# A change to a kernel

A Trainium2 kernel in raw Bass. Each change is traced through the code before it is run; then its result is given, and at the end why.

## The inputs

From the reference program:

~~~python
D_MODEL = 1024
BATCH = 1
SEQ = 256
DEPTH = 2
MIX_WIDTH = D_MODEL
SSD_HEADS = 8
SSD_HEAD_DIM = 64
SSD_INNER = SSD_HEADS * SSD_HEAD_DIM
SSD_GROUPS = 2
SSD_STATE = 128
SSD_CONV = 4
SSD_CHUNK = 256
SSD_XBC = SSD_INNER + 2 * SSD_GROUPS * SSD_STATE
SC_HEADS = 4
SC_HEAD_DIM = 64
SC_WIDTH = SC_HEADS * SC_HEAD_DIM
SC_CONV = 3
NSA_HEADS = 4
NSA_HEAD_DIM = 64
NSA_WIDTH = NSA_HEADS * NSA_HEAD_DIM
NSA_KV = NSA_HEAD_DIM
CMP_BLOCK = 32
CMP_STRIDE = 16
CMP_HIDDEN = 128
SEL_BLOCK = 64
SEL_TOPK = 16
SEL_LOCAL = 2
WINDOW = 512
Q_BLOCK = 128
ROPE_THETA = 10000.0
D_FF = 2752
FFN_CONV = 3
EPS = 1e-6
NEG = -1e30
FORCE = 1e9
IN_SIZES = (SSD_INNER, SSD_XBC, SSD_HEADS, SC_WIDTH, SC_WIDTH, SC_WIDTH, NSA_WIDTH,
            NSA_KV, NSA_KV, NSA_KV, NSA_KV, NSA_KV, NSA_KV, 3 * NSA_HEADS)
N_IN = sum(IN_SIZES)
GRID_W = 64
CTX_LEN = 256
N_MIXERS = 4
N_MOD = 9
D_FF_2 = 2816
ROPE_BASE = 10000.0
ROPE_DIM = 64
NEG_INF = -1e30
MLA_HEADS = 8
MLA_Q_RANK = 512
MLA_NOPE = 128
def setup_inputs(seed=0):
    out = dict(first_inputs(seed))
    for name, value in second_inputs(seed + 1).items():
        if name != "x":
            out[name + "_2"] = value
    return out
def setup_inputs(seed=0):
    import zlib
    import numpy as np
    out = dict(_drawn_inputs(seed))
    spreads = {}
    factors = {'ssd_d': 5.875,
     'ssd_norm_w': 3.509,
     'cmp_k_pos': 8.0,
     'cmp_v_pos': 8.0,
     'ffn_norm_w': 3.17,
     'ffn_conv_b': 3.16,
     'final_norm_w': 2.776,
     'mod_b_2': 2.872,
     'norm_g_2': 8.0,
     'final_norm_g_2': 2.802,
     'mla_q_norm_2': 8.0,
     'mla_kv_norm_2': 8.0,
     'swa_sink_2': 8.0}
    for name, (base, spread) in spreads.items():
        noise = np.random.default_rng([zlib.crc32(name.encode()), seed]).standard_normal(out[name].shape)
        drawn = base * np.exp(spread * noise) if base else spread * noise
        out[name] = jnp.asarray(drawn.astype(out[name].dtype))
    for name, factor in factors.items():
        out[name] = (out[name] * factor).astype(out[name].dtype)
    return out
~~~

## The kernel

This version passes the check below. Parts that the changes do not touch are left out, as marked.

~~~python
from contextlib import ExitStack
import concourse.bass as bass
import numpy as np
from concourse import mybir
F32 = mybir.dt.float32
F32R = mybir.dt.float32r
ALU = mybir.AluOpType
ACT = mybir.ActivationFunctionType
AXX = mybir.AxisListType.X
P = 128
DM = 1024
KD = DM // P
T = 256
# ... lines 14 to 22 left out
CMP_BLOCK, CMP_STRIDE, N_CMP = 32, 16, 15
# ... lines 24 to 30 left out
RAW = 4
HALVES = 2
PANEL = 2048
# ... lines 34 to 37 left out
MOD_PANELS = LAYERS * N_MOD * DM // MODW
# ... lines 39 to 41 left out
for _l in range(LAYERS):
    STAGES += [(f"l{_l}_in", 13, PANEL), (f"l{_l}_out", 4, PANEL), (f"l{_l}_up", FF1_TILES, PANEL),
# ... lines 44 to 50 left out
IN_ORDER = (0, 1, 3, 7, 8, 9, 10, 11, 12, 5, 6, 4)
IN_PANELS = len(IN_ORDER)
MIXED = (6, 4, 5, 0, 1, 2, 3, 7)
# ... lines 54 to 58 left out
SPLIT_AT = {}
for _name, _count, _ in STAGES:
    _order = IN_ORDER if _name.endswith("_in") else DOWN_ORDER if _name == "mla_down" else range(_count)
# ... lines 62 to 64 left out
    for _at in _split:
        SPLIT_AT[_at] = len(SPLIT_AT)
# ... lines 67 to 69 left out
for _name, _steps in ([("l0_down", [*range(0, 14, 2), 13, 15]), ("l1_in", IN_ORDER[5:8:2]), ("l1_out", range(1, 2)),
# ... lines 71 to 79 left out
IN_TWO_GOES = {("l1_in", IN_ORDER[7]), ("l1_out", 1)}
assert all(len(MOD_STEPS[at]) == 1 for at in IN_TWO_GOES)
WHOLE_AFTER = {}
for _l in range(LAYERS):
    WHOLE_AFTER[f"l{_l}_in", IN_ORDER[6]] = [(f"l{_l}_cmp", n) for n in range(2)]
STREAM = ([(name, count, width, True) for name, count, width in STAGES] + [("mod", MOD_PANELS, KD * MODW, False)]
          + [(f"l{l}_cmp", 2, PANEL, False) for l in range(LAYERS)] + [(f"mla_pair{p}", 2, PAIR_W, False) for p in range(4)])
def raws_of(name, n):
    return [(name, 1), (name, 2)] if name.endswith("_in") and n == 1 else [(name, n)]
_mods = {SPLIT_AT[at] + 2: chunks for at, chunks in MOD_STEPS.items()}
ORDER, RAW_AT = [], {}
for (_name, _n), _k in SPLIT_AT.items():
    ORDER += [(n, j, KD * P if n.endswith("_in") and j == 1 else WIDTH[n]) for n, j in raws_of(_name, _n)]
    ORDER += [(n, j, PANEL) for n, j in WHOLE_AFTER.get((_name, _n), ())]
    ORDER += [("mod", g, DM) for g in _mods.get(_k, ())]
# ... lines 95 to 102 left out
    out, at = {}, 0
# ... lines 104 to 107 left out
PARAMS, PARAM_W = table(
# ... lines 109 to 112 left out
    + [("final1", KD), ("cond", KD * 2), ("mod_norm", LAYERS * 3 * KD), ("mod_b", LAYERS * N_MOD * KD),
# ... lines 114 to 119 left out
        self.at = {}
    def take(self, name, n):
        base = self.at.get(name, 0)
        self.at[name] = base + n
# ... lines 124 to 131 left out
def raw_slot(name, n):
    return RAW_AT[name, n] % RAW
def landed_value(name, n):
    return RAW_AT[name, n] // RAW * 16 + 16
def half_used(name, n):
    blocks = (name.endswith("_in") and n == 2) or (name == "swa_qkv" and n in (4, 5)) or ff1_pair(name, n)
    return name.endswith("_in") and n == 1, blocks
def ff1_pair(name, n):
    return name in FF1_UP and n == FF1_TILES - 1
def landed_part(name, n, x):
    first, blocks = half_used(name, n)
    if blocks:
        return x[:, 0:PANEL].rearrange("p (t k c) -> p t k c", t=2, k=KD)[:, :, :, 0:64]
    return x[:, 0:KD * P if first else WIDTH[name]]
def split_part(name, n, x):
    first, blocks = half_used(name, n)
    at = KD * P if (name, n) == raws_of(name, 1)[-1] and name.endswith("_in") else 0
    if blocks:
        return x[:, at:at + KD * P].rearrange("p (k t c) -> p t k c", k=KD, t=2)
    return x[:, 0:KD * P if first else WIDTH[name]]
# ... lines 152 to 158 left out
def half_slot(name, n):
    return SPLIT_AT[name, n] % HALVES
def two_blocks(nc, xT, ctxT, params_d, consts_d, weights, out_d):
    ctx = ExitStack()
    with ctx:
        bytes_at = [nc.sbuf_base + 31 & ~31]
        def sb(name, shape, dt=F32, at=None):
            off = bytes_at[0] if at is None else at
            size = 4 * int(np.prod(shape[1:])) + 31 & ~31
            if at is None:
                bytes_at[0] += size
            assert off + size <= nc.sbuf_usable_end, name
            return nc.alloc_sbuf_tensor_at("sb_" + name, shape, dt, offset=off)
        sems = {}
        def S(name):
            if name not in sems:
                sems[name] = ctx.enter_context(nc.semaphore(name))
            return sems[name]
        raw = [sb(f"raw{s}", [P, PANEL]) for s in range(RAW)]
        w_hi = [sb(f"w_hi{s}", [P, PANEL], F32R) for s in range(HALVES)]
        w_lo = [sb(f"w_lo{s}", [P, PANEL], F32R) for s in range(HALVES)]
        res = sb("res", [P, KD, 2 * T])
        H = bytes_at[0]
        bytes_at[0] += 32768
        h_wide = [sb(f"h_{n}", [P, KD, 2 * T], F32R, at=H + 16384 * i) for i, n in enumerate(("hi", "lo"))]
        h_thin = [sb(f"hx_{n}", [P, KD, T], F32R, at=H + 8192 * i) for i, n in enumerate(("hi", "lo"))]
        raw_in = [sb(f"raw_{n}", [P, KD - 1, RAW_W], F32R, at=H + 16384 + 7232 * i) for i, n in enumerate(("hi", "lo"))]
        ropet = sb("ropet", [P, 2, 2 * T], at=H + 16384)
        cbT = sb("cbT", [P, GROUPS, 384], at=H + 20480)
        tpos = sb("tpos", [P, CMP_BLOCK * N_CMP + 20], at=H + 23552)
        tpos_of = tpos[:, 0:CMP_BLOCK * N_CMP].rearrange("p (c i n) -> p c i n", c=2, i=CMP_BLOCK // 2)
        kvr = sb("kvr", [P, T], at=H + 25600)
        kvv = sb("kvv", [P, T], at=H + 28672)
        sct = sb("sct", [P, 2, T], at=H + 26624)
# ... lines 193 to 202 left out
        cond = sb("cond", [P, 2, DM])
# ... lines 204 to 212 left out
        A = bytes_at[0]
        bytes_at[0] += 12288
        sbS = sb("sbS", [P, 2, 512], at=A)
        sbP = sb("sbP", [P, 2, 512], at=A + 4096)
        sbPT = sb("sbPT", [P, 2, 512], at=A + 8192)
        nP = sb("nP", [P, 2, 2, 512], at=A)
        nPT = sb("nPT", [P, 2, 512], at=A + 8192)
        decays = [sb(f"decays{i}", [P, 2, 384], at=H + at) for i, at in enumerate((16384, 29696))]
        latP = sb("latP", [P, 2, 2, 512], at=A)
        latPT = sb("latPT", [P, 2, 512], at=A + 8192)
        q_scale = sb("q_scale", [P, 3, 4])
        sil = sb("sil", [P, 2, 2 * T], at=A)
        prod = sb("prod", [P, 2 * T], at=A + 4096)
        ucv = sb("ucv", [P, 2, 2, 2 + T], at=A + 6144)
        products = sb("products", [P, DM], at=A + 6144)
        raw_end = [sb(f"raw_end_{n}", [P, RAW_W], F32R, at=A + 6144 + 2048 * i) for i, n in enumerate(("hi", "lo"))]
        cond_diag = sb("cond_diag", [P, 2, 512], at=A + 4096)
        cva = sb("cva", [P, 2, 2, T], at=H)
        raw_last = [sb(f"raw_last_{n}", [P, T], F32R, at=H + 4096 + 1024 * i) for i, n in enumerate(("hi", "lo"))]
        swS = sb("swS", [P, 2, 2, 512], at=A)
        swr = sb("swr", [P, 2, 2 * T], at=A)
        nPC = sb("nPC", [P, 2, 2, 16])
        hid_parts = sb("hid_parts", [P, P])
        pick = sb("pick", [P, 2, N_CMP])
# ... lines 237 to 241 left out
        hid = sb("hid", [P, 2, N_CMP])
        kc = sb("kc", [P, 2, N_CMP])
        vc = sb("vc", [N_CMP, 64])
        bank = [ctx.enter_context(nc.psum_tensor(f"bank{b}", [P, 512], F32)) for b in range(8)]
# ... lines 246 to 256 left out
        U, at = region(0, U_TILES, UW)
        xc, at = region(at, 8, T)
        xdt, at = region(at, 2, INNER)
        yss = U[:, 0:4, PAD:UW]
        nsa_y = U[:, 4:6, PAD:UW]
        krq, at = region(at, 4, T)
        tm, at = region(at, 2, TM)
        acsT, at = region(at, T)
        nPCT, at = region(at, 2, P)
        lat_hi = sb("lat_hi", [P, 6, 512], F32R, at=M)
        lat_lo = [sb(f"lat_lo{i}", [P, 3, 512], F32R, at=H + 16384 * i + 10240) for i in range(2)]
        key_rope, at = region(6 * 512, 512)
# ... lines 269 to 279 left out
        sq_q, at = region(KD * 2 * T, 8, T)
        sq_qrot, at = region(at, 8, T)
        sq_k, at = region(at, SWA_KV, 512)
        sq_v, at = region(at, 4, T)
# ... lines 284 to 309 left out
        def out_bank(m):
            return bank[(0, 2, 3, 4, 5, 6, 0, 2)[m]]
        def in_bank(j):
# ... lines 313 to 319 stand in the diff
        def swa_unit(u):
            return u // 2, u % 2, slice(u % 2 * P, (u % 2 + 1) * P), halves
        def streams(n):
# ... lines 323 to 325 left out
        def _(sp):
# ... lines 327 to 329 left out
            for k, (name, n, width) in enumerate(ORDER):
                if (name, n) == ("l0_in", 1):
                    sp.dma_start(params[:, :], params_d).then_inc(S("params_in"), 16)
                if (name, n) == ("l0_in", 2):
# ... lines 334 to 337 left out
                slot = raw_slot(name, n)
# ... lines 339 to 341 left out
                sp.dma_start(raw[slot][:, 0:width], src[:, 0:width]).then_inc(S(f"landed{slot}"), 16)
# ... lines 343 to 363 left out
        def _(pe):
# ... lines 365 to 377 left out
            def panel(name, n):
                pe.wait_ge(S("raw_free"), RAW_AT[raws_of(name, n)[-1]] + 1 + RAW)
                slot = half_slot(name, n)
                return w_hi[slot], w_lo[slot]
            def panel_part(name, n, k):
# ... lines 383 to 388 left out
                slot = half_slot(name, n)
                return w_hi[slot], w_lo[slot]
            def whole(name, n):
                slot = raw_slot(name, n)
                pe.wait_ge(S(f"landed{slot}"), landed_value(name, n))
                return raw[slot]
# ... lines 395 to 446 left out
            def first_panels(name, order, ready, sums, sums_at=4):
                ws = {}
                for s in order:
                    at = slice(s * T, (s + 1) * T)
                    for n in range(2):
# ... lines 452 to 461 left out
                        if s == order[1]:
                            last.then_inc(S("panels_used"), 1)
            def project_by_stream(name, ready):
# ... lines 465 to 467 left out
                for n in range(KD // 2):
                    w = panel(name, n)
                    for s, at in ((0, slice(0, T)), (1, slice(T, 2 * T))) if n == KD // 2 - 1 else ((0, slice(0, 2 * T)),):
                        for t in range(2):
# ... lines 472 to 484 left out
                            if n < KD // 2 - 1:
                                last.then_inc(S("panels_used" if t else "half_panel"), 1)
                            else:
                                last.then_inc(S("panels_used" if s and t else "part_done"), 1)
                return sums
            def down_by_stream(name, mid_base):
# ... lines 491 to 496 left out
                for m in range(KD):
# ... lines 498 to 504 left out
                    last.then_inc(S("panels_used" if m < KD - 2 else "part_done"), 1)
                for m in (KD - 2, KD - 1):
# ... lines 507 to 512 left out
                    last.then_inc(S("panels_used"), 1)
                return sums
            def project(name, N, ready):
                b = take("res_done", KD)
                h = h_of(N)
                for n in range(KD // 2):
                    w = panel(name, n)
                    for t in range(2):
# ... lines 521 to 528 left out
                        last.then_inc(S("panels_used" if t else "half_panel"), 1)
            def down(name, N, mid_base):
# ... lines 531 to 534 left out
                for n in range(KD * per):
# ... lines 536 to 547 left out
                    last.then_inc(S("panels_used"), 1)
            def up(name, count, N, sem, ready=None, first=0):
                b = take(sem, count)
                h = h_of(N)
                for n in range(first, count):
# ... lines 553 to 561 left out
                    last.then_inc(S("panels_used"), 1)
                return b
            def ffn1_raw(l):
# ... lines 565 to 570 left out
                for n in range(FF1_TILES):
# ... lines 572 to 585 left out
                    last.then_inc(S("panels_used"), 1)
            def ffn2_raw(name):
# ... lines 588 to 593 left out
                for n in range(FF2_TILES):
# ... lines 595 to 609 left out
                    last.then_inc(S("panels_used"), 1)
# ... lines 611 to 617 left out
            def mixers(l):
# ... lines 619 to 622 left out
                w = panel(L + "_in", 0)
# ... lines 624 to 628 left out
                last.then_inc(S("panels_used"), 1)
                held = {}
                def in_steps(a, b):
                    for i in range(a, b):
                        j, t, k = i // 16, i // 8 % 2, i % 8
                        if t == k == 0:
                            held[0] = panel(L + "_in", IN_ORDER[j])
                            if j >= 3:
                                pe.wait_ge(S("in_evac"), e + (j if j > 9 else j - 1))
                        last = mm3(in_bank(j)[:, t * T:(t + 1) * T], cols(held[0], (t * KD + k) * P),
                                   both(h, slice(None), k), k == 0, k == KD - 1)
                        if t and k == KD - 1:
                            last.then_inc(S("panels_used"), 1)
                in_steps(16, 56)
# ... lines 643 to 647 left out
                in_steps(56, 72)
# ... lines 649 to 660 left out
                in_steps(72, 96)
# ... lines 662 to 665 left out
                for i in range(CMP_BLOCK // 2):
                    for c in range(2):
                        rows, at = 64 * c + 32 * (i % 2), (16 * c + i) * N_CMP
# ... lines 669 to 671 left out
                def spread_condition(i):
                    if l == 0:
                        pe.wait_ge(S("cond_diag"), 4 * i + 4)
                        if i:
                            pe.wait_ge(S("cond_act"), i)
                        mm(bank[7][:, :], inv[1024][:, :], cond_diag[:, i % 2, :], True, True).then_inc(S("cond_spread"), 1)
                x, d, n0 = 8 * l, 4 * l, 4 * l
                def scores(u):
                    i, _, qs, W = nsa_unit(u)
                    if u == 0:
# ... lines 682 to 688 stand in the diff
                            mm(bank[2 + h2][:, r * W:(r + 1) * W], krq[rows, 2 + i, qs], krq[rows, r ^ h2, 0:W], True, True)
                    mm(compressed(u), krq[:, 2 + i, qs], kc[:, :, :].rearrange("p h n -> p (h n)"), True,
                       True).then_inc(S("nsa_scored"), 1)
                in_steps(96, 100)
                pe.wait_ge(S("hid_copied"), l + 1)
                mm(bank[6][:, P:P + 2 * N_CMP], hid_parts[:, :], pick[:, :, :].rearrange("p c n -> p (c n)"),
                   True, True).then_inc(S("hid_sum"), 1)
                in_steps(100, 108)
                pe.wait_ge(S("hid_ready"), l + 1)
                mm(bank[6][:, 160:160 + N_CMP], par(f"k_w2{l}"), hid[:, 0, :], True, True)
                mm(bank[6][0:N_CMP, 192:256], hid[:, 1, :], par(f"v_w2{l}"), True, True).then_inc(S("cmp_kv"), 1)
                spread_condition(0)
                in_steps(108, 120)
                spread_condition(1)
# ... lines 703 to 716 stand in the diff
                    if g and l == 0:
                        pe.wait_ge(S("cond_act"), 4)
                    B, C = xc[:, 4 + g, :], xc[:, 6 + g, :]
                    mm(bank[6 + g][:, 0:T], B[:, 0:P], C, True, True)
# ... lines 721 to 727 stand in the diff
                        pe.wait_ge(S("ssd_gap"), d + t - 1)
                    for h2, at in enumerate((0, 32)):
                        one = ident[at:at + HEADS, at + 2 * t + h2:at + 2 * t + h2 + 1].to_broadcast([HEADS, P])
                        last = mm(bank[2 + 2 * (t % 2) + h2][:, 0:T], one, acsT[at:at + HEADS, :], True, True)
# ... lines 732 to 742 left out
                def flips(u):
# ... lines 744 to 746 left out
                    else:
                        pe.wait_ge(S("nsa_out"), n0 + u - 1)
                    if u:
                        pe.wait_ge(S("nsa_turned"), n0 + u)
                    else:
                        pe.wait_ge(S("ssd_gap"), d + 4)
                    for h2 in range(2):
                        pe.wait_ge(S("nsa_probs"), 2 * (n0 + u) + h2 + 1)
                        nc.tensor.transpose(bank[6 + u % 2][0:N_CMP, (1 + h2) * P:(2 + h2) * P], nPC[:, u % 2, h2, 0:N_CMP], ident)
# ... lines 756 to 759 left out
                def product(u):
                    _, b, _, _ = nsa_unit(u)
                    pe.wait_ge(S("nsa_turned"), n0 + u + 1)
                    o = bank[6 + u % 2]
                    for h2, rows in enumerate(halves):
                        mm(o[rows, 0:P], vc[:, :], nPCT[0:N_CMP, h2, :], True, False)
# ... lines 766 to 774 left out
                def out_part(n, ks):
                    for t in range(2):
                        for k in ks:
                            if n == t == 0:
                                pe.wait_ge(S("mixed"), m + MIXED.index(k) + 1)
                            last = mm3(out_bank(2 * n + t)[:, 0:T], cols(ws[n], (t * KD + k) * P), both(h, slice(None), k),
                                       k == MIXED[0], k == MIXED[-1])
                        if ks[-1] == MIXED[-1]:
                            last.then_inc(S("panels_used" if t else "half_panel"), 1)
                spread(0)
                in_steps(144, 148)
                spread(1)
                in_steps(148, 152)
                head_pair(0)
                spread(2)
                in_steps(152, 156)
                head_pair(1)
# ... lines 792 to 820 stand in the diff
                for n in (2, 3):
                    ws[n] = panel(L + "_out", n)
                    if n == 3:
                        pe.wait_ge(S("res_done"), r + 2)
                    out_part(n, MIXED)
# ... lines 826 to 842 left out
            for i, n in ((2, 1), (3, 3)):
# ... lines 844 to 849 left out
                last.then_inc(S("panels_used"), 1)
# ... lines 851 to 878 left out
            def pair_keys(p):
# ... lines 880 to 886 left out
                for t in range(2, 4):
# ... lines 888 to 896 left out
                    last.then_inc(S("pair_tile" if t == 2 else "panels_used"), 1)
            def pair_queries(p, scores=None):
# ... lines 899 to 901 left out
                for t in range(4, 7):
                    pair_tile(p, t, w, 4, (t - 4) * 512, 0).then_inc(S("pair_tile" if t < 6 else "panels_used"), 1)
                    if scores and t == 4:
                        scores()
# ... lines 906 to 995 left out
            for n in range(7):
# ... lines 997 to 1039 left out
                last.then_inc(S("panels_used"), 1)
# ... lines 1041 to 1087 left out
        def _(act):
# ... lines 1089 to 1091 left out
            def panel_done(name, n):
                act.wait_ge(S("panels_used"), SPLIT_AT[name, n] + 1)
            def high(name, n):
                before = SPLIT_AT[name, n] - 1
                if before > 0:
                    act.wait_ge(S("panels_used"), before)
                for at in raws_of(name, n):
                    act.wait_ge(S(f"landed{raw_slot(*at)}"), landed_value(*at))
                    last = run(split_part(*at, w_hi[half_slot(name, n)]), landed_part(*at, raw[raw_slot(*at)]), ACT.Copy)
                last.then_inc(S("high"), 1)
            def entry_high(name, n, i):
                slot = raw_slot(name, n)
                if i == 0:
                    act.wait_ge(S("panels_used"), SPLIT_AT[name, n] - 1)
                    act.wait_ge(S(f"landed{slot}"), landed_value(name, n))
                run(k_half(w_hi[half_slot(name, n)], i), k_half(raw[slot], i), ACT.Copy).then_inc(S("high" if i else "entry_high"), 1)
            def sweep(name, count, body, after=None, defer=False, begun=0):
                for n in range(count):
                    def ahead():
                        if n < begun:
                            pass
                        elif n + 2 < count:
                            high(name, n + 2)
                        elif after and (n == count - 2 or not defer):
                            high(after, n + 2 - count)
# ... lines 1117 to 1220 left out
            def project_raw(name, after, gain, shifted=False):
# ... lines 1222 to 1233 left out
                high(after, 1)
# ... lines 1235 to 1243 left out
            def ffn1(l, after):
# ... lines 1245 to 1283 left out
                high(name + "_down", 2)
# ... lines 1285 to 1290 left out
            def down_to_streams(name, after):
# ... lines 1292 to 1316 left out
                high(after, 1)
# ... lines 1318 to 1348 left out
            def ffn2_wide(name, after, shift, **kw):
# ... lines 1350 to 1353 left out
                for m in range(KD - 2):
                    high(name + "_down1", m + 2)
                    tools[0](m)
                enter(after, tools, shift, **kw)
            def mixers(l):
                L = f"l{l}"
                high_input(T)
                high(L + "_in", 1)
                e = take("in_evac", IN_PANELS)
                x = take("xbc_conv", 8)
                def evacuate(j):
                    n = IN_ORDER[j]
                    panel_done(L + "_in", n)
                    src = in_bank(j)[:, :].rearrange("p (a t) -> p a t", a=2)
                    if j == 0:
                        for tb in range(2):
                            last = run(tm[:, tb, :], bank[2 + tb][:, 0:TM], ACT.Copy)
                    elif j == 1:
                        last = run(U[:, U_KCVC:U_KS + 1:2, PAD:UW], src, ACT.Copy)
                    else:
                        last = run(U[:, 2 * n - 2:2 * n, PAD:UW], src, ACT.Silu if j in (7, 8) else ACT.Copy)
                    for t in range(2) if 3 <= j < 7 else ():
                        q = 2 * (j - 3) + t
                        last = run(xc[:, q, :], src[:, t, :], ACT.Identity, scale=par(f"conv_w{l}", 4 * q + 3, 4 * q + 4),
                                   bias=par(f"conv_b{l}", q, q + 1))
                    last.then_inc(S("in_evac"), 1)
                def ahead(j):
                    high(*((L + "_in", IN_ORDER[j + 2]) if j + 2 < IN_PANELS else (L + "_out", j + 2 - IN_PANELS)))
# ... lines 1382 to 1384 left out
                def condition(i):
                    if l == 0:
                        rows = cond[:, :, :].rearrange("p s (q k) -> p s q k", k=KD)
                        act.wait_ge(S("cond_spread"), i + 1)
                        for j in range(4):
                            k, s = divmod(4 * i + j, 2)
                            last = run(rows[:, s, :, k], bank[7][:, j * P:(j + 1) * P], ACT.Silu, scale=float(DM))
                        last.then_inc(S("cond_act"), 1)
                for j in range(6):
                    evacuate(j)
# ... lines 1395 to 1403 left out
                run(hid[:, :, :], bank[6][:, P:P + 2 * N_CMP].rearrange("p (c n) -> p c n", c=2),
# ... lines 1405 to 1408 left out
                evacuate(6)
# ... lines 1410 to 1413 left out
                evacuate(7)
# ... lines 1415 to 1418 left out
                evacuate(8)
                condition(3)
                nc.scalar.preload_act_table(ACT.Exp)
                d, n0 = 4 * l, 4 * l
                def ssd_gap(t):
                    act.wait_ge(S("ssd_spread"), d + t + 1)
                    if t >= 2:
                        act.wait_ge(S("ssd_y"), d + t - 1)
                    for h2 in range(2):
                        hh, p, src = 2 * t + h2, decays[t % 2], bank[2 + 2 * (t % 2) + h2]
                        run(p[:, h2, 0:T], src[:, 0:T], ACT.Relu, bias=acs[:, 0, hh:hh + 1], scale=-1.0)
                        last = run(p[:, h2, T:384], src[:, P:T], ACT.Relu, bias=acs[:, 1, hh:hh + 1], scale=-1.0)
                    last.then_inc(S("ssd_gap"), 1)
                def ssd_exp(t):
                    act.wait_ge(S("ssd_gap"), d + t + 1)
                    p = decays[t % 2][:, :, :]
                    run(p, p, ACT.Exp, scale=-1.0).then_inc(S("ssd_exp"), 1)
                def exps(u):
                    q, W, s = u % 2, nsa_unit(u)[3], stat[:, u % 2, :]
                    act.wait_ge(S("nsa_max"), n0 + u + 1)
                    for h2 in range(2):
                        for r in range(2):
                            p, at = nP[:, q, h2, r * W:(r + 1) * W], 3 * h2 + 1 + r
                            run(p, p, ACT.Exp, bias=s[:, 6 + at:7 + at], scale=0.125, accum_out=s[:, 12 + at:13 + at])
                    for h2 in range(2):
                        p = nPC[:, q, h2, 0:N_CMP]
                        last = run(p, p, ACT.Exp, bias=s[:, 6 + 3 * h2:7 + 3 * h2], scale=0.125)
                    last.then_inc(S("nsa_exp"), 1)
                def copies(u):
                    W = nsa_unit(u)[3]
                    if u:
                        act.wait_ge(S("nsa_prod"), n0 + u)
                    for h2 in range(2):
                        act.wait_ge(S("nsa_flips"), 2 * (n0 + u) + h2 + 1)
                        run(nPT[:, h2, 0:2 * W], bank[4 + h2][:, 0:2 * W], ACT.Copy)
                    run(nPCT[0:N_CMP, :, :], bank[6 + u % 2][0:N_CMP, P:3 * P].rearrange("p (h t) -> p h t", h=2),
                        ACT.Copy).then_inc(S("nsa_turned"), 1)
                def out(u):
                    i, _, qs, _ = nsa_unit(u)
                    act.wait_ge(S("nsa_prod"), n0 + u + 1)
                    run(nsa_y[:, i, qs], bank[6 + u % 2][:, 0:P], ACT.Copy).then_inc(S("nsa_out"), 1)
                def nsa_high(i):
                    act.wait_ge(S("nsa_out"), n0 + 2 * i + 2)
                    run(h_thin[0][:, 6 + i, :], nsa_y[:, i, :], ACT.Copy).then_inc(S("mix_high"), 1)
                square_y, root_y = square_apart(4, lambda k: yss[:, k, :], T, 1)
                def squares(*ks):
# ... lines 1465 to 1484 stand in the diff
                evacuate(10)
                copies(1)
                ahead(10)
                exps(3)
                out(1)
                copies(2)
                run(root_warm[:, :], eps[:, :], ACT.Sqrt)
                evacuate(11)
# ... lines 1493 to 1495 left out
                copies(3)
# ... lines 1497 to 1512 left out
            high("l0_in", 0)
            act.wait_ge(S("norm_sum"), take("norm_sum", 1) + 1)
            run(rstd[:, 0:T], bank[7][:, 0:T], ACT.Sqrt, bias=eps[:, :]).then_inc(S("rms_done"), 1)
            for l in range(LAYERS):
                mixers(l)
                ffn1(l, f"l{l + 1}_in" if l + 1 < LAYERS else "m0a_up0")
# ... lines 1519 to 1523 left out
            high("mla_down", 1)
# ... lines 1525 to 1540 left out
            high("mla_down", 3)
# ... lines 1542 to 1546 left out
            high("mla_pair0", 1)
# ... lines 1548 to 1550 left out
            high("mla_pair0", 0)
# ... lines 1552 to 1554 left out
            def pair_evac(p, tiles):
                qn, qr, qrot, kn, vv = pairs[p % 2]
                dst = [kn[:, 0, :], kn[:, 1, :], vv[:, 0:2, :], vv[:, 2:4, :], qn[:, 0, :], qn[:, 1, :], qr]
                for t in tiles:
# ... lines 1559 to 1566 left out
                    if t == 3 and p < 3:
                        high(f"mla_pair{p + 1}", 1)
                    if t == 6 and p < 3:
                        high(f"mla_pair{p + 1}", 0)
# ... lines 1571 to 1597 left out
            for u in range(16):
# ... lines 1599 to 1608 left out
                if u in (9, 10):
                    high("mla_o", u - 9)
            lat_high(15)
            tools = square_by_stream()
            for n in range(3):
                high(*(("mla_o", n + 2) if n < 2 else ("m0b_up0", 0)))
# ... lines 1615 to 1618 left out
            def swa_panel(n):
# ... lines 1620 to 1629 left out
                if n < 6:
                    high(*(("swa_qkv", n + 2) if n < 5 else ("swa_o", 0)))
# ... lines 1632 to 1663 left out
            high("swa_o", 1)
# ... lines 1665 to 1668 left out
        def _(dve):
# ... lines 1670 to 1672 left out
            def panel_done(name, n):
                dve.wait_ge(S("panels_used"), SPLIT_AT[name, n] + 1)
            def low(name, n):
                dve.wait_ge(S("high"), SPLIT_AT[name, n] + 1)
                s = half_slot(name, n)
                for at in raws_of(name, n):
# ... lines 1679 to 1684 stand in the diff
                else:
                    dve.wait_ge(S("high"), SPLIT_AT[name, n] + 1)
                    dve.wait_ge(S("raw_free"), RAW_AT[name, n] + RAW)
                s = half_slot(name, n)
                V.tensor_tensor(k_half(w_lo[s], i), k_half(raw[raw_slot(name, n)], i), k_half(w_hi[s], i).bitcast(F32),
                                ALU.subtract).then_inc(S("raw_free" if i else "entry_low"), 1)
            def mod_chunk(g):
                if g == 0:
                    dve.wait_ge(S("cond_act"), 4)
                slot = raw_slot("mod", g)
                dve.wait_ge(S(f"landed{slot}"), landed_value("mod", g))
                dve.wait_ge(S("raw_free"), RAW_AT["mod", g] + RAW)
                for s in range(2):
                    link(V.tensor_tensor_reduce(products[:, :], raw[slot][:, 0:DM], cond[:, s, :], 1.0,
# ... lines 1699 to 1704 left out
            def mod_part(name, n, s):
                [g] = MOD_STEPS[name, n]
                slot = raw_slot("mod", g)
                if s == 0:
                    dve.wait_ge(S(f"landed{slot}"), landed_value("mod", g))
                else:
                    dve.wait_ge(S("raw_free"), RAW_AT["mod", g] + RAW)
                link(V.tensor_tensor_reduce(products[:, :], raw[slot][:, 0:DM], cond[:, s, :], 1.0,
                                            par("mod_b", g, g + 1), ALU.mult, ALU.add, modT[:, g, s:s + 1]))
                if s:
                    dve.sem_inc(S("raw_free"), 1)
            def sweep(name, count, body, after=None, defer=False):
                for n in range(count):
                    def ahead():
                        if n + 2 < count:
                            low(name, n + 2)
                        elif after and (n == count - 2 or not defer):
                            low(after, n + 2 - count)
                        if n < count - 1 or not defer:
                            chunks(name, n)
# ... lines 1725 to 1756 left out
            def enter(after, gate_of, gain, shift, landed, first=True, x_done=None, c_half=None):
# ... lines 1758 to 1760 left out
                def add(k, s):
                    at = slice(s * T, (s + 1) * T)
                    landed(k, s)
# ... lines 1764 to 2048 left out
            def ffn2_wide(name, l, c, after, shift, **kw):
# ... lines 2050 to 2058 left out
                def landed(k, s):
# ... lines 2060 to 2063 left out
                enter(after, (l, c), lambda k, s: mod(shift[0], shift[1] + 1, k, s), shift, landed, **kw)
# ... lines 2065 to 2073 left out
            def mixers(l):
                split_done = low_input(lambda k: par(f"attn_norm{l}", k, k + 1))
                low(f"l{l}_in", 1)
                e = take("in_evac", IN_PANELS)
                dve.wait_ge(S("norm_split"), split_done)
                V.memset(tpos[:, CMP_BLOCK * N_CMP:], 0.0)
# ... lines 2080 to 2083 left out
                def conditions(first, end):
                    for i in range(first, end):
                        if i >= 8 and i % 4 == 0:
                            dve.wait_ge(S("cond_spread"), i // 4 - 1)
                        V.tensor_scalar(cond_diag[:, i // 4 % 2, i % 4 * P:(i % 4 + 1) * P], ident, par("cond", i, i + 1),
                                        None, ALU.mult).then_inc(S("cond_diag"), 1)
# ... lines 2090 to 2124 left out
                def keys():
# ... lines 2126 to 2128 left out
                    if l == 0:
                        parts = ident.rearrange("p (c j n) -> p c j n", c=2, j=2)
                        V.memset(kc[:, :, :], 0.0)
                        V.tensor_tensor(pick[:, :, :], parts[:, :, 0, 0:N_CMP], parts[:, :, 1, 0:N_CMP], ALU.add)
# ... lines 2133 to 2140 left out
                    for c, kv in enumerate((kvr, kvv)):
                        tok = kv[:, :].rearrange("p (n j) -> p j n", j=CMP_STRIDE)
                        for half in range(2):
                            i = slice(8 * half, 8 * half + 8)
                            ps = par(f"pos{l}", 16 * c, 16 * c + 16)[:, i].unsqueeze(2).to_broadcast([P, 8, N_CMP])
                            ins = V.tensor_tensor(tpos_of[:, c, i, :], tok[:, 0:CMP_STRIDE:2, half:half + N_CMP], ps,
# ... lines 2147 to 2168 left out
                def in_low(j):
                    low(f"l{l}_in", IN_ORDER[j])
                def in_mod(j):
                    chunks(f"l{l}_in", IN_ORDER[j])
                dt_biased()
                in_low(2)
                in_low(3)
                dt_soft()
                in_low(4)
                keys()
                in_low(5)
                queries()
                conv(0)
                in_low(6)
# ... lines 2183 to 2191 left out
                in_low(7)
# ... lines 2193 to 2198 left out
                for h2, rows in enumerate(halves):
                    V.tensor_copy(kc[rows, h2, :], bank[6][rows, 160:160 + N_CMP])
                V.tensor_copy(vc[:, :], bank[6][0:N_CMP, 192:256]).then_inc(S("kv_ready"), 1)
# ... lines 2202 to 2204 left out
                in_low(8)
# ... lines 2206 to 2209 left out
                d, n0 = 4 * l, 4 * l
# ... lines 2211 to 2214 left out
                def maxes(u):
                    dve.wait_ge(S("nsa_scored"), n0 + u + 1)
                    s, q, b, W = stat[:, u % 2, :], u % 2, u % 2, nsa_unit(u)[3]
                    for h2 in range(2):
                        for r in range(2):
                            at = 3 * h2 + 1 + r
                            V.tensor_tensor_reduce(nP[:, q, h2, r * W:(r + 1) * W], bank[2 + h2][:, r * W:(r + 1) * W],
                                                   causal[:, b, 0:W], 1.0, -3e38, ALU.add, ALU.max, s[:, at:at + 1])
                    for h2 in range(2):
                        ins = V.tensor_tensor_reduce(nPC[:, q, h2, 0:N_CMP], compressed(u)[:, N_CMP * h2:N_CMP * h2 + N_CMP],
                                                     cadd[:, b, 0:N_CMP], 1.0, -3e38, ALU.add, ALU.max, s[:, 3 * h2:3 * h2 + 1])
                    link(ins)
                    V.tensor_scalar(s[:, 6:12], s[:, 0:6], -0.125, None, ALU.mult).then_inc(S("nsa_max"), 1)
                def probs(u):
                    dve.wait_ge(S("nsa_exp"), n0 + u + 1)
                    s, q, W = stat[:, u % 2, :], u % 2, nsa_unit(u)[3]
                    i, b, _, _ = nsa_unit(u)
                    for h2 in range(2):
                        p = nPC[:, q, h2, 0:N_CMP]
                        ins = V.tensor_tensor_reduce(p, p, keep[:, b, 0:N_CMP], 1.0, 0.0, ALU.mult, ALU.add,
                                                     s[:, 12 + 3 * h2:13 + 3 * h2])
                    link(ins)
                    low_sum = s[:, 12:18].rearrange("p (h r) -> p h r", h=2)[:, :, 0]
                    link(V.tensor_scalar(low_sum, low_sum, 1e-20, None, ALU.max))
                    link(V.reciprocal(s[:, 18:24], s[:, 12:18]))
                    link(V.tensor_tensor(s[:, 24:30], s[:, 18:24], gate[:, b, 6 * i:6 * i + 6], ALU.mult))
                    for h2 in range(2):
                        p = nPC[:, q, h2, 0:N_CMP]
                        V.tensor_scalar(p, p, s[:, 24 + 3 * h2:25 + 3 * h2], None, ALU.mult)
                        for r in range(2):
                            p, at = nP[:, q, h2, r * W:(r + 1) * W], 25 + 3 * h2 + r
                            ins = V.tensor_scalar(p, p, s[:, at:at + 1], None, ALU.mult)
                        ins.then_inc(S("nsa_probs"), 1)
# ... lines 2248 to 2251 left out
                def mats(t):
                    dve.wait_ge(S("ssd_exp"), d + t + 1)
                    p = decays[t % 2][:, :, :]
                    c = cbT[:, t // 2, :].unsqueeze(1).to_broadcast([P, 2, 384])
                    V.tensor_tensor(p, p, c, ALU.mult).then_inc(S("ssd_mat"), 1)
                def out(t):
                    dve.wait_ge(S("ssd_y"), d + t + 1)
                    link(V.scalar_tensor_tensor(yss[:, t, :], xc[:, t, :], par(f"d_skip{l}", t, t + 1),
                                                bank[6 + t % 2][:, 0:T], ALU.mult, ALU.add))
                    V.tensor_tensor(yss[:, t, :], yss[:, t, :], U[:, U_Z + t, PAD:UW], ALU.mult).then_inc(S("ssd_out"), 1)
                def mixed_low(n):
                    src, k = (sct[:, n, :], 4 + n) if n < 2 else (nsa_y[:, n - 2, :], 4 + n)
                    dve.wait_ge(S("mix_high"), 4 * l + (2, 3, 1, 4)[n])
                    V.tensor_tensor(h_thin[1][:, k, :], src, h_thin[0][:, k, :].bitcast(F32),
# ... lines 2266 to 2271 stand in the diff
                    V.tensor_tensor(xdt[:, tb, :].rearrange("p (h d) -> p h d", h=HEADS),
                                    bank[4 + tb][:, :].rearrange("p (h d) -> p h d", h=HEADS), d8,
                                    ALU.mult).then_inc(S("xdt_ready"), 1)
                decay_scores(0)
# ... lines 2276 to 2316 stand in the diff
                                    ALU.subtract).then_inc(S("mixed"), 1)
                mixed_low(3)
                low(f"l{l}_out", 1)
                project_raw(f"l{l}_out", f"l{l}_up", lambda k: par(f"ffn_norm{l}", k, k + 1), at=out_bank)
# ... lines 2321 to 2325 left out
            low("l0_in", 0)
# ... lines 2327 to 2329 left out
            for l in range(LAYERS):
                mixers(l)
                ffn1(l, f"l{l + 1}_in" if l + 1 < LAYERS else "m0a_up0")
# ... lines 2333 to 2409 left out
            def landed(k, s):
# ... lines 2411 to 2414 left out
            enter("m0b_up0", (0, 5), lambda k, s: mod(0, 7, k, s), (0, 6), landed, first=False)
# ... lines 2416 to 2511 left out
        at, w = CONSTS[name]
# ... lines 2513 to 2546 left out
        at, w = PARAMS[name]
# ... lines 2548 to 2639 left out
~~~

## The check

Each version is built for the chip and then run in the instruction-level simulator with its race detector on. The run must end, and the outputs must be finite and agree with the reference within bounds. A version can fail by a data race, a semaphore race, a deadlock, NaN or inf, wrong values, a read of memory that it has not written, or a refusal by the build. The simulator fills memory that was never written with NaN and refuses most reads of bytes that still belong to an earlier tile.

## Change 1, to the kernel above

~~~diff
--- before.py
+++ after.py
@@ -313,7 +313,7 @@
             return bank[(j + 1) % 2 if j < 9 else 0]
         halves = (slice(0, 64), slice(64, P))
         def compressed(u):
-            return bank[1][:, 0:2 * N_CMP] if u else bank[2][:, T:T + 2 * N_CMP]
+            return bank[6][:, 384:384 + 2 * N_CMP] if u else bank[2][:, T:T + 2 * N_CMP]
         def nsa_unit(u):
             i, b = u // 2, u % 2
             return i, b, slice(b * P, (b + 1) * P), (b + 1) * P
@@ -682,7 +682,7 @@
                         pe.wait_ge(S("kv_ready"), l + 1)
                     else:
                         pe.wait_ge(S("nsa_max"), n0 + u)
-                    if u == 1:
+                    if u == 2:
                         pe.wait_ge(S("ssd_gap"), d + 3)
                     for r in range(2):
                         for h2, rows in enumerate(halves):
@@ -703,14 +703,17 @@
                 in_steps(120, 132)
                 scores(0)
                 spread_condition(2)
-                in_steps(132, 144)
-                spread_condition(3)
+                in_steps(132, 136)
+                scores(1)
+                in_steps(136, 140)
                 pe.wait_ge(S("xbc_ready"), x + 4)
                 pe.wait_ge(S("acs_ready"), l + 1)
                 for tb in range(2):
                     for t in range(4):
                         last = nc.tensor.transpose(bank[4 + tb][:, t * P:(t + 1) * P], xc[:, t, tb * P:(tb + 1) * P], ident)
                     last.then_inc(S("x_turned"), 1)
+                in_steps(140, 144)
+                spread_condition(3)
                 pe.wait_ge(S("xbc_ready"), x + 8)
                 pe.wait_ge(S("kv_ready"), l + 1)
                 for g in range(GROUPS):
@@ -721,7 +724,7 @@
                     mm(bank[6 + g][:, T:384], B[:, P:T], C[:, P:T], True, True).then_inc(S("cb_ready"), 1)
                 def spread(t):
                     if t == 0:
-                        pe.wait_ge(S("nsa_max"), n0 + 1)
+                        pe.wait_ge(S("nsa_max"), n0 + 2)
                     elif t == 1:
                         pe.wait_ge(S("xdt_ready"), 2 * l + 2)
                     else:
@@ -792,29 +795,29 @@
                 spread(3)
                 in_steps(156, 160)
                 head_pair(2)
-                scores(1)
                 in_steps(160, 162)
                 head_pair(3)
                 flips(0)
+                scores(2)
                 in_steps(162, 166)
-                scores(2)
                 product(0)
-                in_steps(166, 176)
+                in_steps(166, 175)
                 flips(1)
                 scores(3)
-                in_steps(176, 182)
+                in_steps(175, 181)
                 product(1)
                 flips(2)
-                in_steps(182, 188)
+                in_steps(181, 185)
                 product(2)
-                in_steps(188, 192)
-                pe.wait_ge(S("nsa_max"), n0 + 4)
+                in_steps(185, 188)
                 norm(4, T, 512, o=1)
                 flips(3)
+                in_steps(188, 192)
                 product(3)
                 ws[0] = panel(L + "_out", 0)
                 pe.wait_ge(S("in_evac"), e + IN_PANELS)
-                out_part(0, MIXED)
+                out_part(0, MIXED[:3])
+                out_part(0, MIXED[3:])
                 ws[1] = panel(L + "_out", 1)
                 out_part(1, MIXED)
                 pe.wait_ge(S("nsa_out"), n0 + 4)
@@ -1465,20 +1468,27 @@
                     for k in ks:
                         act.wait_ge(S("ssd_out"), d + k + 1)
                         square_y(k)
-                exps(0)
-                ssd_gap(0)
-                ssd_exp(0)
-                ssd_gap(1)
-                ssd_exp(1)
-                ahead(8)
+                for t in range(2):
+                    ssd_gap(t)
+                    ssd_exp(t)
+                if l:
+                    ahead(8)
+                else:
+                    exps(0)
                 ssd_gap(2)
                 ssd_exp(2)
-                evacuate(9)
+                if l:
+                    evacuate(9)
+                    exps(0)
                 ssd_gap(3)
                 ssd_exp(3)
+                if l == 0:
+                    evacuate(9)
+                exps(1)
+                copies(0)
+                if l == 0:
+                    act.wait_ge(S("high"), SPLIT_AT["l0_in", IN_ORDER[10]] + 1)
                 ahead(9)
-                copies(0)
-                exps(1)
                 out(0)
                 exps(2)
                 squares(0, 1, 2, 3)
@@ -1679,6 +1689,12 @@
                     dve.wait_ge(S("raw_free"), RAW_AT[at] + RAW)
                     V.tensor_tensor(split_part(*at, w_lo[s]), landed_part(*at, raw[raw_slot(*at)]),
                                     split_part(*at, w_hi[s]).bitcast(F32), ALU.subtract).then_inc(S("raw_free"), 1)
+            def high(name, n):
+                dve.wait_ge(S("panels_used"), SPLIT_AT[name, n] - 1)
+                for at in raws_of(name, n):
+                    dve.wait_ge(S(f"landed{raw_slot(*at)}"), landed_value(*at))
+                    last = V.tensor_copy(split_part(*at, w_hi[half_slot(name, n)]), landed_part(*at, raw[raw_slot(*at)]))
+                last.then_inc(S("high"), 1)
             def entry_low(name, n, i):
                 if i == 0:
                     dve.wait_ge(S("entry_high"), ENTERED[name, n])
@@ -2266,6 +2282,7 @@
                                     ALU.subtract).then_inc(S("mixed"), 1)
                 maxes(0)
                 in_low(9)
+                maxes(1)
                 for tb in range(2):
                     dve.wait_ge(S("x_turned"), 2 * l + tb + 1)
                     d8 = dt.rearrange("p (b h) -> p b h", b=2)[:, tb, :].unsqueeze(2).to_broadcast([P, HEADS, 64])
@@ -2276,41 +2293,44 @@
                 decay_scores(1)
                 if l:
                     mod_part("l1_in", IN_ORDER[7], 0)
+                    mats(0)
+                    mod_part("l1_in", IN_ORDER[7], 1)
+                    mats(1)
+                    out(0)
+                    in_low(10)
+                    mats(2)
+                    out(1)
                 else:
-                    probs(0)
-                mats(0)
-                if l:
-                    mod_part("l1_in", IN_ORDER[7], 1)
-                mats(1)
-                in_low(10)
-                out(0)
-                mats(2)
-                out(1)
-                if l:
-                    probs(0)
+                    high("l0_in", IN_ORDER[10])
+                    mats(0)
+                    in_low(10)
+                    mats(1)
+                    out(0)
+                    out(1)
+                    mats(2)
+                probs(0)
                 mats(3)
                 out(2)
-                maxes(1)
                 out(3)
                 maxes(2)
+                probs(1)
                 in_low(11)
-                probs(1)
                 probs(2)
                 maxes(3)
                 short_conv(0)
+                probs(3)
                 short_conv(1)
-                probs(3)
                 low(f"l{l}_out", 0)
                 mixed_low(2)
                 short_gate(0)
                 short_gate(1)
                 rms(4, T)
+                mixed_low(0)
+                mixed_low(1)
                 y2 = take("ssd_high", 4)
                 for k in range(4):
                     V.scalar_tensor_tensor(yss[:, k, :], yss[:, k, :], par(f"ssd_norm{l}", k, k + 1), rstd[:, 0:T],
                                            ALU.mult, ALU.mult).then_inc(S("ssd_scaled"), 1)
-                mixed_low(0)
-                mixed_low(1)
                 for k in range(4):
                     dve.wait_ge(S("ssd_high"), y2 + k + 1)
                     V.tensor_tensor(h_thin[1][:, k, :], yss[:, k, :], h_thin[0][:, k, :].bitcast(F32),
~~~

### Trace

1. Hunks in order.
- `compressed(u)`, u>0: `bank[1][:, 0:30]` becomes `bank[6][:, 384:414]`.
- `scores`: the `ssd_gap` d+3 wait moves from u=1 to u=2.
- PE: `scores(1)` moves between `in_steps(132,136)` and `(136,140)`. The transposes move to before `in_steps(140,144)` and `spread_condition(3)`.
- `spread(0)` waits `nsa_max` n0+2.
- PE tail: `scores(2)` follows `flips(0)`, the in_steps splits change, the `nsa_max` n0+4 wait goes, `norm` moves earlier, and `out_part(0)` is cut in two.
- ACT: `exps`, `ahead`, `evacuate(9)` and `copies(0)` are reordered, with a new wait on `high` for l=0.
- DVE: new `high`, writing w_hi and incrementing `high`.
- DVE: `maxes(1)` comes right after `in_low(9)`. `probs`, `mats`, `out` and `mixed_low` are reordered.

2. Bank 6, bytes. Do columns 384:414 overlap anything? The cb products use `[:, 0:T]` and `[:, T:384]`, flips use P:3P, products 0:P, and the hid results stop at 256. No columns overlap. Could the start flag of `compressed` destroy an open sum? The Trainium skill's PSUM page says that `first_mm` clears only bits, over the whole bank. `scores(1)` comes before the cb products, `scores(2)` sits between `flips(0)` and `product(0)`, and `scores(3)` comes after `product(0)`. Each printed single product is complete. Part of `product` and all of `head_pair` are left out, but the scores calls are not inside them. No sum is seen to be cut.

3. Bank 6 shared by engines. PE's cb product writes bank 6 after `xbc_ready` x+8 and `kv_ready`, while DVE's `maxes(1)` may still read columns 384:414. `spread(0)` waits n0+2 only after the cb products. The same PSUM page warns that different engines on one bank and quadrant collide even at disjoint columns. Whether this checker tests that granularity is not shown. It remains a possible conflict of the data-race kind.

4. Banks 2 and 3. `scores(1)` waits `nsa_max` n0+1, so `maxes(0)` has finished, including the compressed part in bank 2. `spread(0)` then needs n0+2, so `maxes(1)` has read banks 2 and 3. `scores(2)` needs `ssd_gap` d+3 and, for t=3 in banks 4 and 5, nothing. Closed.

5. SBUF target of the earlier `maxes(1)`. It writes `nP[:, 1, h2, r*W:(r+1)*W]` with W=256. `nP` is `[P,2,2,512]` at A, so q=1 starts at A+4096: h2=0 fills A+4096 to A+6144 and h2=1 fills A+6144 to A+8192. Who else holds those bytes? `cond_diag = sb("cond_diag", [P, 2, 512], at=A + 4096)` has slot 0 at A+4096 to A+6144 and slot 1 at A+6144 to A+8192. The two regions are identical.

6. When is `cond_diag` last read? For l=0, `spread_condition(i)` reads `cond_diag[:, i % 2, :]`. The i=3 call reads slot 1, A+6144 to A+8192. The new PE order is:
- `scores(0)`, `spread_condition(2)`, `in_steps(132,136)`
- `scores(1)`, whose last matmul increments `nsa_scored` to 2
- `in_steps(136,140)`, the eight transposes, `in_steps(140,144)`
- `spread_condition(3)`

DVE's `maxes(1)` starts with `dve.wait_ge(S("nsa_scored"), n0 + u + 1)`, value 2 for l=0. That value is reached before PE issues `spread_condition(3)`. Slot 0 was read by `spread_condition(2)`, issued before `scores(1)`. The Trainium skill's TensorE page says matmuls complete in program order, so slot 0 is safe. Slot 1 is not.

7. Does another wait hold `maxes(1)` back? DVE order is `maxes(0)`, `in_low(9)`, `maxes(1)`, then `x_turned`.
- `in_low(9)` waits for `high` of panel `IN_ORDER[9]`. ACT makes that by `ahead(7)`, and `high` waits on `panels_used` of SPLIT_AT - 1, the panel at j=7, whose last step is 127. `spread_condition(3)` comes after step 143. The exact place of `ahead(7)` is left out. It falls before the printed `ahead(8)`, most plausibly in the gap between `evacuate(7)` and `evacuate(8)`.
- `low` also waits on `raw_free`, which after Sync's opening increment DVE increments itself, but for PE's increments for the `_cmp` panels, which come before `scores(0)`.
- `mod_chunk(0)` waits `cond_act` 4, but the printed start of the mod steps is `l0_down`, later than here.
- `conditions` for i=12..15 waits `cond_spread` 2, not 4.

No printed wait puts `cond_spread` 4 in front of `maxes(1)`.

8. Is PE held the other way? `spread_condition(3)` waits `cond_diag` 16 and `cond_act` 3. Neither is signalled by `maxes(1)`, so read and write are unordered both ways. Before the change `scores(1)` followed `spread_condition(3)`, the cb products and `head_pair(2)`, so `nsa_scored` 2 implied that the read was finished. The move removed that order. If the write lands first, bank 7 sums score rows instead of the diagonal condition, and `cond` is wrong.

9. New `high` on DVE for l=0. `in_low(9)` has waited `high` of panel 9, so the DVE increment for panel 10 follows ACT's. ACT waits `high` of panel 10 before `ahead(9)`, which splits panel 11. The increments form one chain. The `panels_used` wait is for panel 8, used at step 143, so overwriting that w_hi slot is ordered. The copy is SBUF fp32 into F32R, the same view that `low` reads. Closed.

10. Cycles. `spread(0)` needs `maxes(1)`, which needs `scores(1)`, which needs `maxes(0)`. For l=0, `out(1)` needs `head_pair(1)`, fed by `mats(1)` and ahead of step 156. `evacuate(9)` needs step 159, before `head_pair(2)`. `in_steps(160,..)` needs `evacuate(9)`, ahead of `exps(1)` on ACT. `maxes(2)` needs `scores(2)`, after `flips(0)`, fed by `probs(0)` earlier on DVE. No cycle in these lines.

11. Tail. `out_part(0, MIXED[:3])` starts banks 0 and 2 at k=6. The second call continues both and increments only there. The `mixed` order stays 6,4,5,0,1,2,3,7. `mixed_low(0)` and `(1)` now precede the `ssd_scaled` increments. Whether ACT makes `mix_high` 2 and 3 first stands in left-out lines, so that stays open. `norm` with o=1 no longer meets compressed scores in bank 1, and the wait for j=10 implies `evacuate(8)` is done.

12. Ranking. The bank-6 sharing and the `mix_high` order are only possible faults. The `nP`/`cond_diag` overlap is an exact byte match with no printed ordering, met in layer 0. Wrong values could follow from it, but the race detector meets the unordered pair first. The forecast is a data race on A+6144 to A+8192, between `maxes(1)` on VectorE and the matmul of `spread_condition(3)`.

Verdict before the run: it fails with a data race (chance of passing: 5 in 100).

### Result

The version failed with a data race.

~~~text
RaceCondition: Single-core race (core 0)
READ(sb_cond_diag_105) without proper synchronization with prior op WRITE(sb_nP_92) which is DVE instruction #138, but this READ is only synchronized with DVE instructions through #132.
Prior Instruction I-19106 : DVE TENSOR_TENSOR_REDUCE_ADD_MAX out=[dt.float32@sb_nP_92_set+1536:[[2048, 128], [1, 256]], dt.float32@sb_stat_114_set+36:[[64, 128], [1, 1]]] in=[dt.float32@bank3_set:[[512, 128], [1, 256]], dt.float32@sb_consts_75_set+2048:[[3266, 128], [1, 256]], -300000000000000000000000000000000000000, 1] isa_opcode=174 verify=True op_name=TENSOR_TENSOR_REDUCE_ADD_MAX rd1_en=True subdim=0 shape=CustomDveShape.TTSS imm2=0.0 row=1 perf_max=0 stateful=False 
Current Instruction I-1777 :  PE Matmult wait:S[cond_act]>=3 out=[dt.float32@bank7_set:[[512, 128], [1, 512]]] in=[dt.float32@sb_cond_diag_105_set+512:[[1024, 128], [1, 512]], dt.float32@sb_inv1024_86_set:[[128, 128], [1, 128]]] start_tensor_calc=True stop_tensor_calc=True tile_size=(128, 128) tile_position=(0, 0)  update:S[cond_spread]++1
~~~

## Trying a fix

Steps 5 to 8 found it: DVE's `sb_nP_92_set+1536` write and PE's `sb_cond_diag_105_set+512` read share A+6144. `maxes(1)` must wait for `cond_spread` 4. The same slip in layer 1: `mod_part` writes `products`, A+6144 to A+10240, over fresh scores, so it must go first.

~~~diff
--- before.py
+++ after.py
@@ -2283,4 +2283,9 @@
                 maxes(0)
                 in_low(9)
+                if l:
+                    mod_part("l1_in", IN_ORDER[7], 0)
+                    mod_part("l1_in", IN_ORDER[7], 1)
+                else:
+                    dve.wait_ge(S("cond_spread"), 4)
                 maxes(1)
                 for tb in range(2):
@@ -2293,7 +2298,5 @@
                 decay_scores(1)
                 if l:
-                    mod_part("l1_in", IN_ORDER[7], 0)
                     mats(0)
-                    mod_part("l1_in", IN_ORDER[7], 1)
                     mats(1)
                     out(0)
~~~

`cond_spread` 4 comes from the last read of `cond_diag`, and nothing that PE needs before it appears to depend on `maxes(1)`. In layer 1 both product writes now precede `nP`, after `in_low(9)` has freed the raw slot before them. `mats(0)` could not precede `maxes(1)`, since `spread(0)` waits for it. The bank 6 sharing and the left-out `mix_high` order remain risks, but smaller ones. Chance of passing: 77 in 100.

The patched version failed with a data race.

~~~text
PsumBankConflict: PSUM bank conflict (core 0): DVE READ(bank6) and the earlier PE WRITE(bank6) both use PSUM bank 6, partitions 0-31, and nothing orders them: the earlier instruction is PE instruction #504 and engine DVE is only synchronized with PE instructions through #502. Two engines may not access one 2048-byte PSUM bank within the same 32-partition quadrant at the same time, reads included and whether or not their bytes overlap (here partitions 0-127 on PE and 0-127 on DVE): the bank is one single-ported RAM per partition and the hardware does not arbitrate. On trn2 the NEFF runs to completion and NRT reports TRAINIUM_NC_ERROR_TYPE_PSUM_COLLISION (NRT_EXEC_COMPLETED_WITH_ERR, code 1004), a colliding read can return corrupted data and a colliding Activation or DVE write is mostly dropped; measured for every pairing of a PE write, an Activation read or write and a DVE read or write in one block, clean across quadrants and across banks. Order the two with a semaphore wait, or put them on different banks. (neuron-cc's scheduler fences such pairs, in a pass concourse does not run; T
~~~

### A second try, on top of the first

The first fault is gone; a PSUM conflict that it hid now shows. DVE's read of bank 6 is ordered only through PE #502, likely the matmul that raises `cond_spread`; #504 then fits a `cb_ready` product. `maxes(1)` reads columns 384:414 of bank 6, and no wait holds the g=0 products until `nsa_max` n0+2; the new `compressed` line set this off. The wait must precede those products. The same slip follows at u=2 and u=3: `copies(0)`, `out(0)`, `product(0)` and `flips(2)` use bank 6 around `scores` and `maxes`. Those two units need bank 1, which `evacuate(8)` releases before `ssd_gap` d+3, and `norm` must again wait for `nsa_max` n0+4. Unit 1 cannot use bank 1, since panel j=8 is still summing there. The message is cut after its rule.

~~~diff
--- before.py
+++ after.py
@@ -314,4 +314,6 @@
         halves = (slice(0, 64), slice(64, P))
         def compressed(u):
+            if u > 1:
+                return bank[1][:, 0:2 * N_CMP]
             return bank[6][:, 384:384 + 2 * N_CMP] if u else bank[2][:, T:T + 2 * N_CMP]
         def nsa_unit(u):
@@ -717,4 +719,5 @@
                 pe.wait_ge(S("xbc_ready"), x + 8)
                 pe.wait_ge(S("kv_ready"), l + 1)
+                pe.wait_ge(S("nsa_max"), n0 + 2)
                 for g in range(GROUPS):
                     if g and l == 0:
@@ -811,4 +814,5 @@
                 product(2)
                 in_steps(185, 188)
+                pe.wait_ge(S("nsa_max"), n0 + 4)
                 norm(4, T, 512, o=1)
                 flips(3)
~~~

Unit 1 leaves bank 6 before the cb products, and units 2 and 3 share bank 1 with nothing until `norm`. `maxes(1)` needs only `scores(1)` and `spread_condition(3)`, both issued earlier, and `maxes(3)` needs `scores(3)` and `exps(2)`, so no cycle appears. Left-out waits in `flips`, `head_pair` and `norm`, and the `mix_high` order, could still hide a second fault. Chance of passing: 77 in 100.

The patched version passed the check.

The check passes with all the mends in place. No run tested the layer 1 move or the bank 1 return alone, and the patched version was not run on a chip. That `norm` uses bank 1 rests on left-out lines. The second try's "`maxes(1)` needs only" was too short: DVE reaches it after `maxes(0)`, `in_low(9)` and, in layer 1, both `mod_part` calls, and `spread_condition(3)` counts in layer 0 alone. The patch cures both faults. It gives up bank 6 for u=2 and u=3 and `norm` free of `nsa_max` n0+4; layer 1's `mod_part` calls now stand before `maxes(1)`. Moving `spread_condition(3)` ahead of `scores(1)` was another possible place for the first mend; it was not run, and it rests on left-out lines of `condition` and `conditions`.

## Why change 1 failed

When two engines use two tensors laid over the same bytes with no barrier between the two uses, only a semaphore orders them. A later instruction of the first engine may raise it, if that engine's earlier work is then complete, as it is with matmuls. The rule comes from the code and the first message. Before the change `scores(1)` stood after the last diagonal read in PE's stream, so `nsa_scored` 2 implied that the read was over.

A chip would be exposed as well: the TensorE and VectorE streams are independent, and a late matmul could spread scores in place of `cond` (not run).

The second rule is the one in step 3: PSUM must be ordered by bank and quadrant. Before the change the units after the first kept their compressed scores in bank 1, and `norm` waited for the last of them.

The trace in hindsight. Steps 5 to 8 decided the first run. Step 3's bank 6 doubt proved to be real: the second run shows that the check works by bank and quadrant, so step 2's separate columns could not protect the bank. That the reported write is a cb product is likely, not printed. The `mix_high` doubt of step 11 rests on left-out lines, but the patched version passes with that order unchanged.

The trace missed other hazards, none of them run alone. `scores(2)` writes bank 6 while ACT's `copies(0)` may read it, and `product(0)` writes bank 6 while `maxes(2)` may read it. In layer 1 `mod_part` writes `products` after `maxes(1)`, over `nP` q=1, h2=1, before `exps(1)` reads it. Step 7's placing of `ahead(7)` was a guess.

To carry over. When a producer is moved earlier in one engine's stream, list every buffer that its consumer writes, by byte range with all aliases, and every PSUM bank that it reads or writes, whole. Check that the last earlier use of each comes before a signal that the consumer waits for, and that the next writer of each (of a PSUM bank, the next use by another engine, reads included) comes after the consumer, and for a buffer that the consumer writes, also after whatever reads the consumer's result.
